# Fewer plain gate/up tiles before the seven-product path in both feed-forward blocks, with the preparation work for that path rescheduled

A Trainium2 kernel in Tile, reviewed for correctness before it was run.

## The reference

~~~python
import jax
import jax.numpy as jnp
from jax import lax
import numpy as np
D_MODEL = 1024
BATCH = 1
SEQ = 512
DEPTH = 1
HEAD_DIM = 64
NSA_HEADS = 8
NSA_KV_GROUPS = 2
NSA_CMP_BLOCK = 32
NSA_CMP_STRIDE = 16
NSA_CMP_HIDDEN = 128
NSA_SEL_BLOCK = 64
NSA_SEL_TOPK = 16
NSA_WINDOW = 512
WIN_QBLOCK = 128
NSA_QUERY_CHUNK = 32
MOBA_HEADS = 8
MOBA_BLOCK = 256
MOBA_TOPK = 3
MOBA_QUERY_CHUNK = 16
D_FF = 2816
PLE_DIM = 256
RMS_EPS = 1e-6
NEG_INF = -1e30
TINY = 1e-30
FORCE_SCORE = 1e9
NSA_WIDTH = NSA_HEADS * HEAD_DIM
NSA_KV_WIDTH = NSA_KV_GROUPS * HEAD_DIM
MOBA_WIDTH = MOBA_HEADS * HEAD_DIM
IN_SPLITS = (NSA_WIDTH,) + (NSA_KV_WIDTH,) * 6 + (3 * NSA_HEADS,) + (MOBA_WIDTH,) * 3 + (D_MODEL, D_MODEL)
IN_WIDTH = sum(IN_SPLITS)
kernel_name = "nsa_moba_macaron_hybrid"
def _rmsnorm(x, g):
    xf = x.astype(jnp.float32)
    y = xf * lax.rsqrt(jnp.mean(xf * xf, axis=-1, keepdims=True) + RMS_EPS)
    return (y * g.astype(jnp.float32)).astype(x.dtype)
def _swiglu(x, w1, w3, w2):
    return (jax.nn.silu(x @ w1) * (x @ w3)) @ w2
def _softmax_stats(s, mask):
    s = jnp.where(mask, s.astype(jnp.float32), NEG_INF)
    m = jnp.max(s, axis=-1, keepdims=True)
    e = jnp.where(mask, jnp.exp(s - m), 0.0)
    return e, m, jnp.sum(e, axis=-1, keepdims=True)
def _masked_softmax(s, mask):
    e, _, l = _softmax_stats(s, mask)
    return e / jnp.maximum(l, TINY)
def _alibi_slopes():
    n = NSA_HEADS + MOBA_HEADS
    slopes = jnp.exp2(-8.0 * (jnp.arange(n, dtype=jnp.float32) + 1.0) / n)
    return slopes[0::2], slopes[1::2]
def _nsa_attention(q, k_cmp, v_cmp, k_slc, v_slc, k_win, v_win, gate_logits,
                   cmp_pos_k, cmp_w1_k, cmp_w2_k, cmp_pos_v, cmp_w1_v, cmp_w2_v, slopes):
    B, S = q.shape[0], q.shape[1]
    G, Hg, hd = NSA_KV_GROUPS, NSA_HEADS // NSA_KV_GROUPS, HEAD_DIM
    scale = hd ** -0.5
    qg = q.reshape(B, S, G, Hg, hd).transpose(0, 2, 3, 1, 4)
    k_cmp, v_cmp, k_slc, v_slc, k_win, v_win = [t.transpose(0, 2, 1, 3) for t in
                                                (k_cmp, v_cmp, k_slc, v_slc, k_win, v_win)]
    sl = slopes.reshape(G, Hg)
    t_pos = jnp.arange(S)
    n_c = (S - NSA_CMP_BLOCK) // NSA_CMP_STRIDE + 1
    blk_idx = np.arange(n_c)[:, None] * NSA_CMP_STRIDE + np.arange(NSA_CMP_BLOCK)[None, :]
    def compress(t, pos, w1, w2):
        blocks = t[:, :, blk_idx] + pos
        flat = blocks.reshape(B, G, n_c, NSA_CMP_BLOCK * hd)
        return jax.nn.gelu(flat @ w1) @ w2
    kc = compress(k_cmp, cmp_pos_k, cmp_w1_k, cmp_w2_k)
    vc = compress(v_cmp, cmp_pos_v, cmp_w1_v, cmp_w2_v)
    c_end = jnp.arange(n_c) * NSA_CMP_STRIDE + NSA_CMP_BLOCK - 1
    dist_c = t_pos[:, None] - c_end[None, :]
    s_c = (jnp.einsum('bghtd,bgcd->bghtc', qg, kc).astype(jnp.float32) * scale
           - sl[:, :, None, None] * dist_c.astype(jnp.float32))
    p_c = _masked_softmax(s_c, dist_c >= 0)
    o_cmp = jnp.einsum('bghtc,bgcd->bghtd', p_c.astype(vc.dtype), vc)
    n_sel = S // NSA_SEL_BLOCK
    c_start_np = np.arange(n_c) * NSA_CMP_STRIDE
    c_end_np = c_start_np + NSA_CMP_BLOCK - 1
    s_start_np = np.arange(n_sel) * NSA_SEL_BLOCK
    s_end_np = s_start_np + NSA_SEL_BLOCK - 1
    overlap = ((c_start_np[:, None] <= s_end_np[None, :]) &
               (c_end_np[:, None] >= s_start_np[None, :])).astype(np.float32)
    imp = jnp.einsum('bghtc,cj->bgtj', p_c, jnp.asarray(overlap))
    blk = jnp.arange(n_sel)[None, :]
    cur = (t_pos // NSA_SEL_BLOCK)[:, None]
    causal = blk * NSA_SEL_BLOCK <= t_pos[:, None]
    forced = (blk == 0) | (blk == cur) | (blk == cur - 1)
    imp = jnp.where(causal, jnp.where(forced, FORCE_SCORE, imp), NEG_INF)
    k_top = min(NSA_SEL_TOPK, n_sel)
    _, sel_idx = lax.top_k(imp, k_top)
    k_blk = k_slc.reshape(B, G, n_sel, NSA_SEL_BLOCK, hd)
    v_blk = v_slc.reshape(B, G, n_sel, NSA_SEL_BLOCK, hd)
    C = NSA_QUERY_CHUNK
    nq = S // C
    q_ch = qg.reshape(B, G, Hg, nq, C, hd).transpose(3, 0, 1, 2, 4, 5)
    i_ch = sel_idx.reshape(B, G, nq, C, k_top).transpose(2, 0, 1, 3, 4)
    t_ch = t_pos.reshape(nq, C)
    b_ix = jnp.arange(B)[:, None, None, None]
    g_ix = jnp.arange(G)[None, :, None, None]
    n_keys = k_top * NSA_SEL_BLOCK
    def sel_chunk(args):
        qc, ic, tc = args
        kg = k_blk[b_ix, g_ix, ic].reshape(B, G, C, n_keys, hd)
        vg = v_blk[b_ix, g_ix, ic].reshape(B, G, C, n_keys, hd)
        kpos = (ic[..., None] * NSA_SEL_BLOCK + jnp.arange(NSA_SEL_BLOCK)).reshape(B, G, C, n_keys)
        dist = tc[:, None] - kpos
        s = (jnp.einsum('bghcd,bgcnd->bghcn', qc, kg).astype(jnp.float32) * scale
             - sl[None, :, :, None, None] * dist.astype(jnp.float32)[:, :, None])
        p = _masked_softmax(s, (dist >= 0)[:, :, None])
        return jnp.einsum('bghcn,bgcnd->bghcd', p.astype(vg.dtype), vg)
    o_sel = lax.map(sel_chunk, (q_ch, i_ch, t_ch))
    o_sel = o_sel.transpose(1, 2, 3, 0, 4, 5).reshape(B, G, Hg, S, hd)
    WB = WIN_QBLOCK
    nwb = S // WB
    nw = NSA_WINDOW // WB
    def windows(t):
        tp = jnp.pad(t, ((0, 0), (0, 0), (nw * WB, 0), (0, 0))).reshape(B, G, nwb + nw, WB, hd)
        return jnp.concatenate([tp[:, :, i:i + nwb] for i in range(nw + 1)], axis=3)
    kw = windows(k_win).transpose(2, 0, 1, 3, 4)
    vw = windows(v_win).transpose(2, 0, 1, 3, 4)
    q_blocks = qg.reshape(B, G, Hg, nwb, WB, hd).transpose(3, 0, 1, 2, 4, 5)
    qpos = jnp.arange(nwb)[:, None] * WB + jnp.arange(WB)[None, :]
    kpos_w = jnp.arange(nwb)[:, None] * WB - nw * WB + jnp.arange((nw + 1) * WB)[None, :]
    def win_block(args):
        qb, kb, vb, qp, kp = args
        dist = qp[:, None] - kp[None, :]
        mask = (dist >= 0) & (dist < NSA_WINDOW) & (kp[None, :] >= 0)
        s = (jnp.einsum('bghqd,bgkd->bghqk', qb, kb).astype(jnp.float32) * scale
             - sl[None, :, :, None, None] * dist.astype(jnp.float32))
        p = _masked_softmax(s, mask)
        return jnp.einsum('bghqk,bgkd->bghqd', p.astype(vb.dtype), vb)
    o_win = lax.map(win_block, (q_blocks, kw, vw, qpos, kpos_w))
    o_win = o_win.transpose(1, 2, 3, 0, 4, 5).reshape(B, G, Hg, S, hd)
    g = jax.nn.sigmoid(gate_logits.astype(jnp.float32)).transpose(0, 2, 3, 1, 4)
    o = g[..., 0:1] * o_cmp + g[..., 1:2] * o_sel + g[..., 2:3] * o_win
    return o.transpose(0, 3, 1, 2, 4).reshape(B, S, NSA_WIDTH).astype(q.dtype)
def _moba_attention(q, k, v, slopes):
    B, S, H, hd = q.shape
    L = MOBA_BLOCK
    nb = -(-S // L)
    S_pad = nb * L
    scale = hd ** -0.5
    q, k, v = [jnp.pad(t.transpose(0, 2, 1, 3), ((0, 0), (0, 0), (0, S_pad - S), (0, 0)))
               for t in (q, k, v)]
    t_pos = jnp.arange(S_pad)
    k_blk = k.reshape(B, H, nb, L, hd)
    v_blk = v.reshape(B, H, nb, L, hd)
    q_blk = q.reshape(B, H, nb, L, hd)
    rel = jnp.arange(L)[:, None] - jnp.arange(L)[None, :]
    s_own = (jnp.einsum('bhnqd,bhnkd->bhnqk', q_blk, k_blk).astype(jnp.float32) * scale
             - slopes[None, :, None, None, None] * rel.astype(jnp.float32))
    e_own, m_own, l_own = _softmax_stats(s_own, rel >= 0)
    o_own = jnp.einsum('bhnqk,bhnkd->bhnqd', e_own, v_blk.astype(jnp.float32)).reshape(B, H, S_pad, hd)
    m_own = m_own.reshape(B, H, S_pad, 1)
    l_own = l_own.reshape(B, H, S_pad, 1)
    k_sel = min(MOBA_TOPK, nb - 1)
    if k_sel > 0:
        k_mean = jnp.mean(k_blk.astype(jnp.float32), axis=3)
        gs = jnp.einsum('bhtd,bhnd->bhtn', q.astype(jnp.float32), k_mean)
        cur = t_pos // L
        past = jnp.arange(nb)[None, :] < cur[:, None]
        gs = jnp.where(past, gs, NEG_INF)
        _, idx = lax.top_k(gs, k_sel)
        valid = idx < cur[:, None]
        C = MOBA_QUERY_CHUNK
        nq = S_pad // C
        q_ch = q.reshape(B, H, nq, C, hd).transpose(2, 0, 1, 3, 4)
        i_ch = idx.reshape(B, H, nq, C, k_sel).transpose(2, 0, 1, 3, 4)
        v_ch = valid.reshape(B, H, nq, C, k_sel).transpose(2, 0, 1, 3, 4)
        t_ch = t_pos.reshape(nq, C)
        b_ix = jnp.arange(B)[:, None, None, None]
        h_ix = jnp.arange(H)[None, :, None, None]
        n_keys = k_sel * L
        def sel_chunk(args):
            qc, ic, vc, tc = args
            kg = k_blk[b_ix, h_ix, ic].reshape(B, H, C, n_keys, hd)
            vg = v_blk[b_ix, h_ix, ic].reshape(B, H, C, n_keys, hd)
            kpos = (ic[..., None] * L + jnp.arange(L)).reshape(B, H, C, n_keys)
            mask = jnp.broadcast_to(vc[..., None], (B, H, C, k_sel, L)).reshape(B, H, C, n_keys)
            dist = (tc[:, None] - kpos).astype(jnp.float32)
            s = (jnp.einsum('bhcd,bhcnd->bhcn', qc, kg).astype(jnp.float32) * scale
                 - slopes[None, :, None, None] * dist)
            e, m, l = _softmax_stats(s, mask)
            return jnp.einsum('bhcn,bhcnd->bhcd', e, vg.astype(jnp.float32)), m, l
        o_s, m_s, l_s = lax.map(sel_chunk, (q_ch, i_ch, v_ch, t_ch))
        o_s, m_s, l_s = [a.transpose(1, 2, 0, 3, 4).reshape(B, H, S_pad, a.shape[-1]) for a in (o_s, m_s, l_s)]
        m_tot = jnp.maximum(m_own, m_s)
        a_own = jnp.exp(m_own - m_tot)
        a_s = jnp.exp(m_s - m_tot)
        o = (o_own * a_own + o_s * a_s) / (l_own * a_own + l_s * a_s)
    else:
        o = o_own / l_own
    return o[:, :, :S].transpose(0, 2, 1, 3).reshape(B, S, H * hd).astype(k.dtype)
def _layer(h, p_i, ffn1_norm, ffn1_w1, ffn1_w3, ffn1_w2, mix_norm, w_in,
           cmp_pos_k, cmp_w1_k, cmp_w2_k, cmp_pos_v, cmp_w1_v, cmp_w2_v,
           w_up_nsa, w_up_moba, w_out, ffn2_norm, ffn2_w1, ffn2_w3, ffn2_w2,
           ple_norm, w_ple_gate, w_ple):
    B, S = h.shape[0], h.shape[1]
    h = h + 0.5 * _swiglu(_rmsnorm(h, ffn1_norm), ffn1_w1, ffn1_w3, ffn1_w2)
    u = _rmsnorm(h, mix_norm)
    z = u @ w_in
    offs = np.cumsum((0,) + IN_SPLITS)
    parts = [z[..., int(offs[i]):int(offs[i + 1])] for i in range(len(IN_SPLITS))]
    q_n = parts[0].reshape(B, S, NSA_HEADS, HEAD_DIM)
    kv_n = [t.reshape(B, S, NSA_KV_GROUPS, HEAD_DIM) for t in parts[1:7]]
    g_n = parts[7].reshape(B, S, NSA_KV_GROUPS, NSA_HEADS // NSA_KV_GROUPS, 3)
    q_m, k_m, v_m = [t.reshape(B, S, MOBA_HEADS, HEAD_DIM) for t in parts[8:11]]
    gate_a, gate_b = parts[11], parts[12]
    slopes_n, slopes_m = _alibi_slopes()
    y_n = _nsa_attention(q_n, kv_n[0], kv_n[1], kv_n[2], kv_n[3], kv_n[4], kv_n[5], g_n,
                         cmp_pos_k, cmp_w1_k, cmp_w2_k, cmp_pos_v, cmp_w1_v, cmp_w2_v, slopes_n) @ w_up_nsa
    y_m = _moba_attention(q_m, k_m, v_m, slopes_m) @ w_up_moba
    mixed = jax.nn.sigmoid(gate_a) * y_n + jax.nn.sigmoid(gate_b) * y_m
    h = h + mixed @ w_out
    h = h + 0.5 * _swiglu(_rmsnorm(h, ffn2_norm), ffn2_w1, ffn2_w3, ffn2_w2)
    gate_p = jax.nn.sigmoid(_rmsnorm(h, ple_norm) @ w_ple_gate)
    h = h + gate_p * (p_i @ w_ple).astype(h.dtype)
    return h
def setup_inputs(seed: int = 0) -> dict:
    key = jax.random.key(seed)
    ks = iter(jax.random.split(key, 40))
    def nrm(shape, scale):
        return jax.random.normal(next(ks), shape, jnp.float32) * scale
    def gain(shape):
        return 1.0 + nrm(shape, 0.02)
    L, D, F = DEPTH, D_MODEL, D_FF
    cmp_in = NSA_CMP_BLOCK * HEAD_DIM
    return {
        "x": nrm((BATCH, SEQ, D), 1.0),
        "p": nrm((L, BATCH, SEQ, PLE_DIM), 1.0),
        "ffn1_norm": gain((L, D)),
        "ffn1_w1": nrm((L, D, F), D ** -0.5),
        "ffn1_w3": nrm((L, D, F), D ** -0.5),
        "ffn1_w2": nrm((L, F, D), F ** -0.5),
        "mix_norm": gain((L, D)),
        "w_in": nrm((L, D, IN_WIDTH), D ** -0.5),
        "cmp_pos_k": nrm((L, NSA_CMP_BLOCK, HEAD_DIM), 0.1),
        "cmp_w1_k": nrm((L, cmp_in, NSA_CMP_HIDDEN), cmp_in ** -0.5),
        "cmp_w2_k": nrm((L, NSA_CMP_HIDDEN, HEAD_DIM), NSA_CMP_HIDDEN ** -0.5),
        "cmp_pos_v": nrm((L, NSA_CMP_BLOCK, HEAD_DIM), 0.1),
        "cmp_w1_v": nrm((L, cmp_in, NSA_CMP_HIDDEN), cmp_in ** -0.5),
        "cmp_w2_v": nrm((L, NSA_CMP_HIDDEN, HEAD_DIM), NSA_CMP_HIDDEN ** -0.5),
        "w_up_nsa": nrm((L, NSA_WIDTH, D), NSA_WIDTH ** -0.5),
        "w_up_moba": nrm((L, MOBA_WIDTH, D), MOBA_WIDTH ** -0.5),
        "w_out": nrm((L, D, D), D ** -0.5),
        "ffn2_norm": gain((L, D)),
        "ffn2_w1": nrm((L, D, F), D ** -0.5),
        "ffn2_w3": nrm((L, D, F), D ** -0.5),
        "ffn2_w2": nrm((L, F, D), F ** -0.5),
        "ple_norm": gain((L, D)),
        "w_ple_gate": nrm((L, D, D), D ** -0.5),
        "w_ple": nrm((L, PLE_DIM, D), PLE_DIM ** -0.5),
        "final_norm": gain((D,)),
    }
def reference(x, p, ffn1_norm, ffn1_w1, ffn1_w3, ffn1_w2, mix_norm, w_in,
              cmp_pos_k, cmp_w1_k, cmp_w2_k, cmp_pos_v, cmp_w1_v, cmp_w2_v,
              w_up_nsa, w_up_moba, w_out, ffn2_norm, ffn2_w1, ffn2_w3, ffn2_w2,
              ple_norm, w_ple_gate, w_ple, final_norm):
    h = x
    for i in range(DEPTH):
        h = _layer(h, p[i], ffn1_norm[i], ffn1_w1[i], ffn1_w3[i], ffn1_w2[i], mix_norm[i], w_in[i],
                   cmp_pos_k[i], cmp_w1_k[i], cmp_w2_k[i], cmp_pos_v[i], cmp_w1_v[i], cmp_w2_v[i],
                   w_up_nsa[i], w_up_moba[i], w_out[i], ffn2_norm[i], ffn2_w1[i], ffn2_w3[i], ffn2_w2[i],
                   ple_norm[i], w_ple_gate[i], w_ple[i])
    return _rmsnorm(h, final_norm)
_drawn_inputs = setup_inputs
def setup_inputs(seed=0):
    import zlib
    import numpy as np
    out = dict(_drawn_inputs(seed))
    spreads = {}
    factors = {'ffn1_norm': 6.888,
     'mix_norm': 7.796,
     'cmp_pos_k': 8.0,
     'cmp_pos_v': 28.592,
     'ffn2_norm': 8.0,
     'ple_norm': 64.0,
     'final_norm': 8.131,
     'w_ple_gate': 3.683}
    for name, (base, spread) in spreads.items():
        noise = np.random.default_rng([zlib.crc32(name.encode()), seed]).standard_normal(out[name].shape)
        drawn = base * np.exp(spread * noise) if base else spread * noise
        out[name] = jnp.asarray(drawn.astype(out[name].dtype))
    for name, factor in factors.items():
        out[name] = (out[name] * factor).astype(out[name].dtype)
    return out
~~~

## The kernel before

This version passed the check below.

Parts that the change does not touch are left out, as marked.

~~~python
from contextlib import ExitStack
import concourse.bass as bass
import concourse.tile as tile
from concourse import mybir
from concourse.masks import make_identity
from concourse._compat import with_exitstack
F32 = mybir.dt.float32
F32R = mybir.dt.float32r
AF = mybir.ActivationFunctionType
ALU = mybir.AluOpType
AX = mybir.AxisListType
P = 128
S = 512
D = 1024
KD = D // P
FF = 2816
NF = FF // P
BIG = 1e30
EPS = 1e-6
NC_BLK = 31
PLAIN = {"a": 6, "b": 5}
class Weights:
    def __init__(self, nc, pools, units, ahead, split):
        self.nc, (self.raw, self.hl) = nc, pools
        self.units, self.ahead, self.nsplit = units, ahead, split
        self.loaded, self.parts, self.at = {}, {}, 0
        self.n_load = self.n_split = 0
        self.out_pool = None
        self.hi_on_pool = set()
        self.pieces = 2
        self.limit = len(units)
    def _load(self):
        u = self.n_load
        ap = self.units[u][1]
        t = self.raw.tile([P, 1024], F32, tag="raw", name=f"raw{u}")
        w = ap.shape[-1]
        if u >= self.pieces:
            self.nc.sync.dma_start(t[:, :w], ap)
        self.loaded[u] = (t, w)
        self.n_load += 1
    def load_piece(self, u, a, b):
        while self.n_load <= u:
            self._load()
        self.nc.sync.dma_start(self.loaded[u][0][:, a:b], self.units[u][1][:, a:b])
    def _split(self):
        u = self.n_split
        while self.n_load <= u:
            self._load()
        t, w = self.loaded.pop(u)
        nc = self.nc
        if len(self.units[u]) > 2:
            hl = self.out_pool.tile([P, 2, 1024], F32R, tag=f"whl{u}", name=f"whl{u}")
        else:
            hl = self.hl.tile([P, 2, 1024], F32R, tag="whl", name=f"whl{u}")
        src, hi, lo = t[:, :w], hl[:, 0, :w], hl[:, 1, :w]
        key = self.units[u][0]
        if key[0] == "wgate":
            both = hl.rearrange("p z c -> p (z c)")[:, :2 * w].rearrange("p (k z c) -> p z k c", z=2, c=24)
            src, hi, lo = src.rearrange("p (k c) -> p k c", c=24), both[:, 0], both[:, 1]
        early = key[0] == "win" and key[1] < 7
        if key[0] in self.hi_on_pool and not early:
            nc.gpsimd.tensor_scalar(hi, src, 1.0, 0.0, op0=ALU.mult, op1=ALU.add)
        else:
            nc.scalar.activation(hi, src, AF.Copy)
        nc.vector.tensor_sub(lo, src, hi.bitcast(F32))
        self.parts[u] = hl
        self.n_split += 1
    def split_piece(self, u, a, b, hl):
        t = self.loaded[u][0]
        self.nc.gpsimd.tensor_scalar(hl[:, 0, a:b], t[:, a:b], 1.0, 0.0, op0=ALU.mult, op1=ALU.add)
        self.nc.vector.tensor_sub(hl[:, 1, a:b], t[:, a:b], hl[:, 0, a:b].bitcast(F32))
    def skip(self, n):
        for u in range(n):
            self.loaded.pop(u)
        self.n_split = self.at = n
        self._split()
    def get(self, key):
        u = self.at
        assert self.units[u][0] == key, (self.units[u][0], key)
        n = len(self.units)
        while self.n_split <= min(u + self.nsplit, n - 1, self.limit):
            if len(self.units[self.n_split]) > 2 and self.out_pool is None:
                break
            self._split()
        while self.n_load <= min(u + self.ahead, n - 1):
            self._load()
        self.at += 1
        return self.parts.pop(u)
    def take(self, key):
        u = self.at
        assert self.units[u][0] == key and self.n_split == u, (self.units[u][0], key)
        while self.n_load <= min(u + 2, len(self.units) - 1):
            self._load()
        self.at = self.n_split = u + 1
        return self.loaded.pop(u)[0]
@with_exitstack
def tile_hybrid_layer(ctx: ExitStack, tc: tile.TileContext, io, out):
    nc = tc.nc
    PSUM = bass.MemoryType.PSUM
    act, dve, pool, pe = nc.scalar, nc.vector, nc.gpsimd, nc.tensor
    def sbuf(stack, name, bufs=1):
        return stack.enter_context(tc.tile_pool(name=name, bufs=bufs, reuse_waits="tile"))
    cst = sbuf(ctx, "cst")
    hp = sbuf(ctx, "hp")
    up = sbuf(ctx, "up")
    nrm = sbuf(ctx, "nrm", 2)
    wraw = sbuf(ctx, "wraw", 3)
    whl = sbuf(ctx, "whl", 3)
    ps = ctx.enter_context(tc.tile_pool(name="ps", bufs=2, space=PSUM))
    def bank(tag, name):
        return ps.tile([P, 512], F32, tag=tag, name=name, bufs={"s": 3, "po": 1}.get(tag, 2))
    units = []
    for f in range(NF):
        units += [(("w1a", f), io["w1a"][f])]
        if f < PLAIN["a"]:
            units += [(("w3a", f), io["w3a"][f])]
    W2 = [(0, 8), (8, 16), (16, 22)]
    for d in range(KD):
        units += [(("w2a", d, c), io["w2a"][d][:, a * P:b * P]) for c, (a, b) in enumerate(W2)]
    win = lambda t: (("win", t), io["win"][t])
    cw1 = lambda kv, c: (("cw1", kv, c), io["cw1"][kv][c])
    units += [win(0), win(1), (("wgate",), io["wgate"]), win(3), win(4)] + [cw1(0, 0), win(5), cw1(0, 1), win(6), cw1(1, 0), cw1(1, 1), win(7)]
    GA, GB = 23, 31
    n0, n1 = 3, 3
    W0 = [8, 9, 10] + [GA + x for x in range(n0)]
    W1 = [11, 12, 13] + [GA + n0 + x for x in range(n1)]
    W5 = [GA + x for x in range(n0 + n1, KD)]
    fill_order = W0 + W1 + list(range(14, 23)) + W5
    units += [win(t) for t in fill_order]
    for d2 in range(4):
        units += [win(GB + 2 * d2), win(GB + 2 * d2 + 1)]
        units += [(("un", d2), io["wun"][d2]), (("um", d2), io["wum"][d2])]
    units += [(("wo", d), io["wo"][d]) for d in range(KD)]
    for f in range(NF):
        units += [(("w1b", f), io["w1b"][f])]
        if f < PLAIN["b"]:
            units += [(("w3b", f), io["w3b"][f])]
    for d in range(KD):
        units += [(("w2b", d, c), io["w2b"][d][:, a * P:b * P]) for c, (a, b) in enumerate(W2)]
    units += [(("ple", k), io["wple"][k * P:(k + 1) * P, :]) for k in range(2)]
    units += [(("wpg", k), io["wpg"][k * P:(k + 1) * P, :], 1) for k in range(KD)]
    W = Weights(nc, (wraw, whl), units, 4, 2)
    h = [None] * KD
    warm = hp.tile([P, P], F32, tag="h7", name="warm")
    dve.memset(warm, 0.0)
    dummy = cst.tile([P, 1], F32, name="dummy")
    act.activation(dummy, warm[:, 0:1], AF.Copy)
    wb = bank("po", "warm")
    for _ in range(2):
        pe.matmul(wb, lhsT=warm, rhs=warm.unsqueeze(1).to_broadcast([P, 4, P]), start=True, stop=True)
    gain = cst.tile([P, 4, KD], F32, name="gain")
    act.dma_start(gain, io["gains"])
    W.hi_on_pool = {"win"}
    for k in range(KD):
        h[k] = hp.tile([P, S], F32, tag=f"h{k}", name=f"h{k}")
        nc.sync.dma_start(h[k], io["xT"][:, k, :])
        if k % 2 == 0:
            for u in range(2):
                W.load_piece(u, k * P, k * P + 256)
    ident = cst.tile([P, P], F32, name="ident")
    make_identity(nc, ident)
    ones = cst.tile([P, P], F32, name="ones")
    pool.memset(ones, 1.0)
    eps = cst.tile([P, 1], F32, name="eps")
    pool.memset(eps, EPS)
    uh, ul = [None] * KD, [None] * KD
    ssum, last_part = [None], [None]
    def scaled(d, n, squares=True):
        uh[d] = up.tile([P, S], F32R, tag=f"uh{d}", name=f"uh{n}_{d}")
        ul[d] = up.tile([P, S], F32R, tag=f"ul{d}", name=f"ul{n}_{d}")
        g = gain[:, n, d:d + 1]
        last_part[0] = act.activation(uh[d], h[d], AF.Identity, scale=g)
        dve.scalar_tensor_tensor(ul[d], h[d], g, uh[d].bitcast(F32), op0=ALU.mult, op1=ALU.subtract)
        if squares:
            add_squares(d, n)
    def add_squares(d, n):
        if d == 0:
            ssum[0] = nrm.tile([P, S], F32, tag="ssum", bufs=1, name=f"ssum{n}")
            act.activation(ssum[0], h[d], AF.Square)
        else:
            sq = nrm.tile([P, S], F32, tag="sq", name=f"sq{n}_{d}")
            act.activation(sq, h[d], AF.Square)
            dve.tensor_add(ssum[0], ssum[0], sq)
    def norm_rows(n):
# ... lines 185 to 187 left out
        c = nrm.tile([P, 8], F32, tag="rc", bufs=1, name=f"rc{n}")
# ... lines 189 to 193 left out
        r = nrm.tile([P, S], F32, tag="R", bufs=1, name=f"R{n}")
# ... lines 195 to 204 left out
    def ffn_seven(sfx, n, PLAIN, again, first=None):
# ... lines 206 to 213 left out
        H = S // 2
        Q = D // 2
        def parts(t, src):
            act.activation(t[:, 0], src, AF.Copy)
            dve.tensor_sub(t[:, 1], src, t[:, 0].bitcast(F32))
        def gate(f, b1, b3):
            t1 = tp.tile([P, S], F32, tag="t1", name=f"t1{sfx}{f}")
            dve.tensor_mul(t1, b1, R)
            act.activation(t1, t1, AF.Silu)
            if f < PLAIN - 1:
                t3 = tp.tile([P, S], F32, tag="t3", name=f"t3{sfx}{f}")
            else:
                t3 = gf[f] = home(f)
            dve.tensor_mul(t3, b3, R)
            dve.tensor_mul(t3, t3, t1)
            if f < PLAIN - 1:
                ghl[f] = gp.tile([P, 2, S], F32R, tag=f"g{f}", name=f"g{sfx}{f}")
                parts(ghl[f], t3)
        def home(f):
            j = f - (PLAIN - 1)
            if j < 2 * KD:
                return up.tile([P, S], F32, tag=("uh", "ul")[j // KD] + str(j % KD), name=f"gf{sfx}{f}")
            return hp.tile([P, S], F32, tag=f"h{j - 2 * KD}", name=f"gf{sfx}{f}")
        lo_, hi_ = slice(0, H), slice(H, S)
        f11, f13, f2, f42 = [], [], [], []
        form = {
            "b11": lambda k, z: f11[k][:, z],
            "t1": lambda k, z: f13[k][:, z, lo_],
            "t3": lambda k, z: f13[k][:, z, hi_],
            "b21": lambda k, z: f2[k][:, z, lo_],
            "b22": lambda k, z: f2[k][:, z, hi_],
            "t4": lambda k, z: f42[k][:, z, lo_],
            "t2": lambda k, z: f42[k][:, z, hi_],
        }
        def form_tiles():
            t = fp.tile([P, 4, 2, H], F32R, tag="fa", name="f11")
            f11.extend(t[:, k] for k in range(4))
            for to, c in ((f13, "b"), (f2, "c"), (f42, "d")):
                for x in range(2):
                    t = fp.tile([P, 2, 2, S], F32R, tag=f"f{c}{x}", name=f"f{c}{x}")
                    to.extend(t[:, k] for k in range(2))
        def normal(d):
            dve.scalar_tensor_tensor(h[d], h[d], gain[:, n - 1, d:d + 1], R, op0=ALU.mult, op1=ALU.mult)
        def forms(k):
            if not f11:
                form_tiles()
            a, b = h[k], h[k + 4]
            parts(f11[k], a[:, lo_])
            parts(f2[k], b)
            dve.tensor_sub(a[:, lo_], a[:, lo_], a[:, hi_])
            dve.tensor_sub(a[:, hi_], a[:, hi_], b[:, hi_])
            dve.scalar_tensor_tensor(b[:, hi_], a[:, lo_], -1.0, b[:, hi_], op0=ALU.mult, op1=ALU.subtract)
            dve.tensor_add(b[:, lo_], b[:, lo_], b[:, hi_])
            parts(f13[k], a)
            parts(f42[k], b)
        raw1, raws, sums, s2h, A, B, L, x1, u2, c1, c2, ba, bb, bd = ({} for _ in range(14))
        def load_sums(f):
            if f >= NF:
                return
            t = sums[f] = sp.tile([P, 2, Q], F32, tag="s13", name=f"s13{f}")
            nc.sync.dma_start(t[:, 0], w1[f][:, 0:Q])
            nc.sync.dma_start(t[:, 1], w3[f][:, Q:D])
            pool.dma_start(t, w3[f][:, 0:Q].unsqueeze(1).to_broadcast([P, 2, Q]), accum_op=ALU.add)
        def load_last(f):
            if f >= NF:
                return
            t = raws[f] = sp.tile([P, 2, Q], F32, tag="lr", name=f"lr{f}")
            nc.sync.dma_start(t[:, 1], w3[f][:, Q:D])
        def prep_s2(f):
            t = hp.tile([P, Q], F32, tag=f"h{6 + f % 2}", name=f"s2{f}")
            dve.tensor_add(t, sums[f][:, 1], raw1[f][:, 0:Q])
            s2h[f] = sp.tile([P, 2, Q], F32R, tag="s2h", name=f"s2h{f}")
            act.activation(s2h[f][:, 0], t, AF.Copy)
            dve.tensor_add(raws[f][:, 0], t, raw1[f][:, Q:D])
            dve.tensor_sub(s2h[f][:, 1], t, s2h[f][:, 0].bitcast(F32))
        def high(to, f, src, name):
            t = to[f] = W.hl.tile([P, 2, 1024], F32R, tag="whl", name=f"{name}{f}")
            act.activation(t[:, 0], src, AF.Copy)
        def low(t, src):
            dve.tensor_sub(t[:, 1], src, t[:, 0].bitcast(F32))
        def flat(t):
            return t.rearrange("p a c -> p (a c)")
        def prod(b, w, c0, kind, first):
            fm = form[kind]
            for k in range(4):
                c = slice(c0 + k * P, c0 + (k + 1) * P)
                for wz, z in ((0, 0), (0, 1), (1, 0)):
                    pe.matmul(b, lhsT=w[:, wz, c], rhs=fm(k, z), start=(first and k == 0 and wz + z == 0),
                              stop=(k == 3 and wz == 1), skip_group_check=not first)
        def finish_t(f):
            t = hp.tile([P, H], F32, tag="h5", name=f"t{f}")
            dve.tensor_add(t, bb[f], x1[f])
            c2[f] = tp.tile([P, S], F32, tag="t3", name=f"c2{f}")
            dve.tensor_sub(c2[f][:, hi_], bd[f], t)
        def finish_c12(f):
            dve.tensor_add(c1[f][:, hi_], bb[f], x1[f])
            act.activation(c1[f][:, hi_], c1[f][:, hi_], AF.Silu)
        def finish_c21(f):
            dve.tensor_sub(c2[f][:, lo_], bd[f], u2[f])
            gf[f] = home(f)
            dve.tensor_mul(gf[f], c2[f], c1[f])
        late = iter(range(PLAIN - 1, NF))
        def convert(m, pool_, tag):
            for x in range(m):
                f = next(late, None)
                if f is None:
                    return
                if x == 0:
                    t = pool_.tile([P, m, 2, S], F32R, tag=tag, name=f"g{sfx}{tag}")
                ghl[f] = t[:, x]
                parts(ghl[f], gf[f])
        def up_first(b1, b3):
            ws = [fp.tile([P, 2, 1024], F32R, tag=t, name=f"whl{u}") for u, t in enumerate(("fa", "fb0"))]
            odd = sp.tile([P, S], F32, tag="s2h", name="odd")
            ssum[0] = nrm.tile([P, S], F32, tag="ssum", bufs=1, name="ssum0")
            sqs = []
            with tc.manual_schedule():
                for k in range(KD):
                    if k % 2 == 0:
                        W.split_piece(0, k * P, k * P + 256, ws[0])
                    scaled(k, first, False)
                    if k % 2 == 0:
                        W.split_piece(1, k * P, k * P + 256, ws[1])
                    c = slice(k * P, (k + 1) * P)
                    for b, w in zip((b1, b3), ws):
                        mm3(b, w[:, :, c], uh[k], ul[k], k == 0, k == KD - 1)
                    if k % 2 == 0:
                        sq2 = sp.tile([P, 2, S], F32, tag=("s13", "lr")[k // 4], name=f"sq0_{k}")
                    act.activation(sq2[:, k % 2], h[k], AF.Square)
                    sqs.append(sq2[:, k % 2])
                    if k == 5:
                        pool.tensor_add(odd, sqs[1], sqs[3])
                act.activation(dummy, eps, AF.Sqrt)
                pool.tensor_add(odd, odd, sqs[5])
                pool.tensor_add(odd, odd, sqs[7])
                W.skip(2)
                for k in range(2, KD, 2):
                    dve.tensor_add(ssum[0], sqs[0] if k == 2 else ssum[0], sqs[k])
                W._split()
                dve.tensor_add(ssum[0], ssum[0], odd)
        W.limit = W.at + 2 * PLAIN - 1
        last = R = None
        todo = [lambda d=d: normal(d) for d in (0, 4, 1, 5, 2, 6, 3, 7)], *([lambda k=k: forms(k)] for k in range(4))
        todo = list(todo)
        for f in range(PLAIN):
            b1, b3 = bank("mm", f"p1{sfx}{f}"), bank("s", f"p3{sfx}{f}")
            if first is not None and f == 0:
                up_first(b1, b3)
            else:
                for b, key in ((b1, "w1"), (b3, "w3")):
                    w = W.get((key + sfx, f))
                    for k in range(KD):
                        c = slice(k * P, (k + 1) * P)
                        mm3(b, w[:, :, c], uh[k], ul[k], k == 0, k == KD - 1)
                    if R is None:
                        with tc.issue_after(last_mm[0].ins):
                            R = norm_rows(sfx)
            if last is not None:
                gate(*last)
            last = (f, b1, b3)
            if R is not None and todo:
                for x in todo.pop(0):
                    x()
            if f == PLAIN - 2:
                for x in range(2):
                    load_sums(PLAIN + x)
                    load_last(PLAIN + x)
        raw1[PLAIN] = W.take(("w1" + sfx, PLAIN))
        high(A, PLAIN, raw1[PLAIN], "wa")
        low(A[PLAIN], raw1[PLAIN])
        prep_s2(PLAIN)
        gate(*last)
        with tc.manual_schedule():
            for f in range(PLAIN, NF + 1):
                now, old, end = f < NF, f > PLAIN, f == NF - 1
                if now:
                    ba[f] = bank("mm", f"pa{sfx}{f}")[:, :H]
                    prod(ba[f], A[f], 0, "b11", True)
                if old and now:
                    finish_t(f - 1)
                    low(L[f - 1], flat(raws[f - 1]))
                    load_last(f + 1)
                if now:
                    high(B, f, flat(sums[f]), "wb")
                    low(B[f], flat(sums[f]))
                    load_sums(f + 2)
                    xu = hp.tile([P, 2, H], F32, tag=f"h{3 + f % 2}", name=f"xu{f}")
                    x1[f], u2[f] = xu[:, 0], xu[:, 1]
                    act.activation(x1[f], ba[f], AF.Copy)
                    bb[f] = bank("s", f"pb{sfx}{f}")[:, :H]
                    prod(bb[f], s2h[f], 0, "t2", True)
                    prod(ba[f], A[f], Q, "b21", False)
                    dve.tensor_add(u2[f], bb[f], x1[f])
                if old:
                    prod(bb[f - 1], L[f - 1], 0, "b22", False)
                if now:
                    c1[f] = tp.tile([P, S], F32, tag="t1", name=f"c1{f}")
                    act.activation(c1[f][:, lo_], ba[f], AF.Silu)
                    if end:
                        high(L, f, flat(raws[f]), "wl")
                        low(L[f], flat(raws[f]))
                        convert(1, sp, "s13")
                    else:
                        raw1[f + 1] = W.take(("w1" + sfx, f + 1))
                        high(A, f + 1, raw1[f + 1], "wa")
                        low(A[f + 1], raw1[f + 1])
                    bd[f] = bank("t", f"pd{sfx}{f}")[:, :H]
                    prod(bd[f], B[f], 0, "t3", True)
                    if end:
                        prod(bb[f], B[f], Q, "t1", False)
                if old:
                    finish_c12(f - 1)
                if end:
                    finish_t(f)
                elif now:
                    prep_s2(f + 1)
                if old:
                    prod(bd[f - 1], L[f - 1], Q, "t4", False)
                if now and not end:
                    prod(bb[f], B[f], Q, "t1", False)
                if old:
                    finish_c21(f - 1)
                if end:
                    W.limit = len(W.units)
                    W._split()
                    convert(1, sp, "s13")
                    convert(1, sp, "lr")
                    convert(2, fp, "fa")
                elif now:
                    high(L, f, flat(raws[f]), "wl")
            W._split()
            convert(2, fp, "fb0")
            convert(2, fp, "fb1")
            W._split()
            for x in "cd":
                convert(2, fp, f"f{x}0")
                convert(2, fp, f"f{x}1")
            for tag in ("lr", "s2h", "s2h"):
                convert(1, sp, tag)
            for d in range(KD):
                h[d] = hp.tile([P, S], F32, tag=f"h{d}", name=f"hq{d}")
                pool.dma_start(h[d], again[:, d, :])
        for d in range(KD):
            b = bank("t", f"p2{sfx}{d}")
            for c, (a, e) in enumerate(W2):
                w = W.get(("w2" + sfx, d, c))
                for f in range(a, e):
                    s = slice((f - a) * P, (f - a + 1) * P)
                    mm3(b, w[:, :, s], ghl[f][:, 0], ghl[f][:, 1], f == 0, f == NF - 1)
            dve.scalar_tensor_tensor(h[d], b, 0.5, h[d], op0=ALU.mult, op1=ALU.add)
            scaled(d, n)
        st.close()
    ffn_seven("a", 1, PLAIN["a"], io["xT"], 0)
    hs = nc.dram_tensor("h_spill", (P, KD, S), F32).ap()
    for d in range(KD):
        act.dma_start(hs[:, d, :], h[d])
    mx = ExitStack()
    op_ = sbuf(mx, "o")
    mc = sbuf(mx, "mc")
    at = ExitStack()
    Rm = [None]
    def proj(key, name, tag="mm"):
        w = W.get(("win", key))
        b = bank(tag, name)
        for k in range(KD):
            c = slice(k * P, (k + 1) * P)
            mm3(b, w[:, :, c], uh[k], ul[k], k == 0, k == KD - 1)
            yield
        return b
    kp = sbuf(at, "kv", 2)
    qp = sbuf(at, "q", 4)
    cp = sbuf(at, "cmp", 2)
    tmp = sbuf(at, "tmp", 2)
    pp = sbuf(at, "p", 3)
    ptp = sbuf(at, "pt", 3)
    sm = sbuf(at, "sm", 4)
    def q_tile(t, name):
        b = yield from proj(t, name)
        qf = tmp.tile([P, S], F32, tag="f", name=name + "f")
        dve.scalar_tensor_tensor(qf, b, -0.125, Rm[0], op0=ALU.mult, op1=ALU.mult)
        q = qp.tile([P, 2, S], F32R, tag="q", name=name)
        for a in range(2):
            r, o = slice(64 * a, 64 * a + 64), slice(64 - 64 * a, 128 - 64 * a)
            act.activation(q[r, a], qf[r], AF.Copy)
            dve.tensor_sub(q[o, a], qf[r], q[r, a].bitcast(F32))
        return q
    def k_tile(t, name):
        b = yield from proj(t, name)
        kf = tmp.tile([P, S], F32, tag="f", name=name + "f")
        dve.tensor_mul(kf, b, Rm[0])
        kk = kp.tile([P, 2, 2, S], F32R, tag="k", name=name)
        for a in range(2):
            r, o = slice(64 * a, 64 * a + 64), slice(64 - 64 * a, 128 - 64 * a)
            act.activation(kk[r, a, 0], kf[r], AF.Copy)
            dve.tensor_sub(kk[r, a, 1], kf[r], kk[r, a, 0].bitcast(F32))
            pool.dma_start(kk[o, a], kk[r, a])
        return kk
    def v_tile(t, name):
        b = yield from proj(t, name)
        vf = tmp.tile([P, S], F32, tag="f", name=name + "f")
        dve.tensor_mul(vf, b, Rm[0])
        v = kp.tile([P, 4, 2, P], F32R, tag="v", name=name)
        yield
        yield
        tb = bank("t", name + "t")
        for j in range(4):
            pe.transpose(tb[:, j * P:(j + 1) * P], vf[:, j * P:(j + 1) * P], ident)
        src = tb.rearrange("p (j a d) -> p j a d", j=4, a=2)
        act.activation(v[:, :, :, 0:64], src, AF.Copy)
        dve.tensor_sub(v[:, :, :, 64:128], src, v[:, :, :, 0:64].bitcast(F32))
        return v
    ga = [None] * KD
    def ga_tile(d):
        b = yield from proj(GA + d, f"ga{d}")
        ga[d] = hp.tile([P, S], F32, tag=f"h{d}", name=f"ga{d}")
        dve.tensor_mul(ga[d], b, Rm[0])
    def drain(gen):
        while True:
            try:
                next(gen)
            except StopIteration as e:
                return e.value
    dist = mc.tile([P, S], F32, name="dist")
    pool.iota(dist, pattern=[[-1, S]], base=384, channel_multiplier=1, allow_small_or_imprecise_dtypes=True)
    pool.affine_select(out=dist, in_=dist, pattern=[[-1, S]], compare_op=ALU.is_ge, fill=BIG, base=384, channel_multiplier=1)
    distc = mc.tile([P, 4, 32], F32, name="distc")
    pool.iota(distc, pattern=[[P, 4], [-16, 32]], base=-31, channel_multiplier=1, allow_small_or_imprecise_dtypes=True)
    pool.affine_select(out=distc, in_=distc, pattern=[[P, 4], [-16, 32]], compare_op=ALU.is_ge, fill=BIG, base=-31, channel_multiplier=1)
    rmask = mc.tile([P, 4], F32, name="rmask")
    pool.memset(rmask, 1.0)
    pool.affine_select(out=rmask, in_=rmask, pattern=[[P, 4]], compare_op=ALU.is_ge, fill=0.0, base=-31, channel_multiplier=1)
    hmask = mc.tile([P, 4], F32, name="hmask")
# ... lines 546 to 548 left out
    pos = mc.tile([P, 2, 32], F32, name="pos")
    pool.dma_start(pos, io["pos"])
    cw2 = mc.tile([P, 2, P], F32, name="cw2")
# ... lines 552 to 554 left out
    bias = [hp.tile([P, 4, 4, 32], F32, tag=f"h{6 + g}", name=f"bc{g}") for g in range(2)]
# ... lines 556 to 558 left out
    def slope_tile(slope, name):
        t = sm.tile([P, S], F32, tag="sd", name=name, bufs=2)
        pool.tensor_scalar(t, dist, slope, 1.0, op0=ALU.mult, op1=ALU.mult)
        return t
    def cmp_in(kv, b):
        f = hp.tile([P, S], F32, tag=f"h{4 + kv}", name=f"cf{kv}")
# ... lines 565 to 567 left out
        xa = ptp.tile([P, 2, 8, 2, 32], F32, tag="pt", name=f"xa{kv}")
# ... lines 569 to 576 left out
    def cmp_parts(kv, xa):
        x = kp.tile([P, 16, 2, 64], F32R, tag="k", name=f"x{kv}")
# ... lines 579 to 582 left out
    def cmp_hidden(kv, x):
        b = bank("mm", f"ch{kv}")
        for c in range(2):
            w = W.get(("cw1", kv, c))
            for j in range(8):
                pe.matmul(b[:, :256], lhsT=x[:, c * 8 + j].rearrange("p a c -> p (a c)"), rhs=w[:, :, j * P:(j + 1) * P],
                          start=(c == 0 and j == 0), stop=(c == 1 and j == 7))
            if c == 0:
                yield
        e = cp.tile([64, 2, P], F32, tag="he", name=f"he{kv}", bufs=1)
# ... lines 593 to 599 left out
        hid = cp.tile([P, 64], F32, tag="hid", name=f"hid{kv}")
        act.activation(hid, tb[:, :64], AF.Copy)
        return hid
    gts = mc.tile([P, 4, 24], F32, name="gates")
    kc = mc.tile([P, 2, 2, 32], F32R, name="kc")
    vcz = mc.tile([P, 2, 4, P], F32R, name="vcz")
    def cmp_finish(hk, hv):
# ... lines 607 to 611 left out
        hr = cp.tile([P, 2, 4, 32], F32, tag="hr", name="hr", bufs=1)
# ... lines 613 to 616 left out
        vf = tmp.tile([P, 2, 4, 64], F32, tag="f", name="vcf")
# ... lines 618 to 621 left out
    def cmp_scores(g, q):
        s = tmp.tile([P, 16, 32], F32, tag="f", name=f"cp{g}")
# ... lines 624 to 637 left out
        mn = sm.tile([P, 16], F32, tag="cmn", name=f"cmn{g}")
# ... lines 639 to 641 left out
        l = sm.tile([P, 16], F32, tag="cl", name=f"cl{g}")
# ... lines 643 to 656 left out
    JG = [(0, 0, 4), (1, 0, 3), (2, 0, 2), (3, 2, 1)]
    last_exp = [None]
    class Branch:
# ... lines 660 to 663 left out
        def stats(self):
            self.p = [None] * 4
            self.mn = sm.tile([P, 4], F32, tag="mn", name=self.name + "mn")
            self.l = sm.tile([P, 4], F32, tag="l", name=self.name + "l")
        def soft(self, i, b):
            w = (i + 1) * P
            p = self.p[i] = pp.tile([P, w], F32, tag=f"p{i}", name=f"{self.name}p{i}")
# ... lines 671 to 673 left out
        def scores(self, i):
            if i == 3 and self.p is None:
                self.stats()
            w = (i + 1) * P
            if self.p[i] is None:
                b = bank("s", f"{self.name}s{i}")
                q = self.q[:, i * P:(i + 1) * P]
                if i == 0 and self.pair is not None:
                    self.pair.stats()
                    for z in range(2):
# ... lines 684 to 689 left out
            if i == 0:
                dve.reciprocal(self.l, self.l)
                if self.gate is not None:
                    dve.tensor_mul(self.l, self.l, gts[:, :, self.gate])
                for ii in (3, 2, 1, 0):
                    pool.tensor_scalar(self.p[ii], self.p[ii], self.l[:, ii:ii + 1], 1.0, op0=ALU.mult, op1=ALU.mult)
        def probs(self, x):
# ... lines 697 to 702 left out
            t = ptp.tile([P, 2, S], F32R, tag="pt", name=f"{n}pt{x}")
# ... lines 704 to 710 left out
        def values(self, x):
            head = self.head
            if x == 0 and self.first:
                head["po"] = bank("po", head["name"] + "po")
            po = head["po"]
            js = [0] if x == 0 else [1] if x == 1 else [2, 3]
            for j in js:
                for z in range(2):
                    pe.matmul(po[:, j * P:], lhsT=self.v[:, j, :], rhs=self.pt[j][:, z],
                              start=(self.first and j == 0 and z == 0), stop=(self.last and self.cmp is None and j == 3 and z == 1))
            if x == 2 and self.last:
                if self.cmp is not None:
                    vc, pc = self.cmp
                    for z in range(2):
# ... lines 725 to 727 left out
                t = tmp.tile([P, S], F32, tag="f", name=head["name"] + "e")
                act.activation(t[r], po[q], AF.Copy)
                dve.tensor_add(o[r], po[r], t[r])
    o_n = [op_.tile([P, S], F32, tag=f"on{t}", name=f"on{t}") for t in range(4)]
    o_m = [op_.tile([P, S], F32, tag=f"om{t}", name=f"om{t}") for t in range(4)]
# ... lines 733 to 737 left out
    for k in range(KD):
        for z, a in enumerate((uh[k], ul[k])):
            pe.matmul(bg[0:48], lhsT=wg_[:, 48 * k:48 * k + 48], rhs=a, start=(k == 0 and z == 0), stop=(k == KD - 1 and z == 1))
    xak = cmp_in(0, bk)
    xav = cmp_in(1, bv)
    gf = tmp.tile([48, S], F32, tag="f", name="gf")
# ... lines 744 to 791 left out
    def chunks(tiles):
        return sum((9 if t[:2] == "cs" else 1) if isinstance(t, str) else 9 + (2 if t in (6, 10) or (11 <= t < 23 and (t - 11) % 3 == 2) else 0) for t in tiles)
    class Fill:
        def __init__(self, tiles, slots, front=0):
            self.gen, self.n, self.slots, self.done, self.k = filler(tiles), chunks(tiles), slots, 0, 0
            self.front = front
        def __call__(self):
            self.k += 1
            want = self.front * min(self.k, 8) // 8 + (self.n - self.front) * self.k // self.slots
            while self.done < want:
                next(self.gen, None)
                self.done += 1
# ... lines 804 to 807 left out
    def step(br, fill):
        old = hist.pop(0)
        hist.append(br)
        if br is not None:
            br.scores(3)
        fill()
        if old is not None:
            old.probs(0)
        if br is not None:
            br.scores(2)
        fill()
        if old is not None:
            old.probs(1)
        if br is not None:
            br.scores(1)
        if old is not None:
            old.values(0)
        fill()
        if old is not None:
            old.probs(2)
        if br is not None:
            br.scores(0)
        if old is not None:
            old.values(1)
        fill()
        if old is not None:
            old.values(2)
    def nsa_group(g, q, kk, v, pc, fill, at_end=None):
# ... lines 836 to 844 left out
    pcs = [cp.tile([P, 2, S], F32R, tag="pc", name=f"pc{g}") for g in range(2)]
# ... lines 846 to 860 left out
    def gb_tile(d):
        b = yield from proj(GB + d, f"gb{d}")
        t = (dnp[0] if d else op_).tile([P, S], F32, tag="gb", name=f"gb{d}")
# ... lines 864 to 877 left out
    for t in range(8):
        oh.append(dp.tile([P, S], F32R, tag=f"oh{t}", name=f"oh{t}"))
        ol.append(dp.tile([P, S], F32R, tag=f"ol{t}", name=f"ol{t}"))
# ... lines 881 to 892 left out
    for d2 in range(4):
# ... lines 894 to 903 left out
        for e in range(2):
# ... lines 905 to 909 left out
            mh.append(dp.tile([P, S], F32R, tag=f"mh{d}", name=f"mh{d}"))
            ml.append(dp.tile([P, S], F32R, tag=f"ml{d}", name=f"ml{d}"))
            split2(mh[d], ml[d], t)
            h[d] = hp.tile([P, S], F32, tag=f"h{d}", name=f"hr{d}")
            act.dma_start(h[d], hs[:, d, :])
    hs2 = nc.dram_tensor("h_spill2", (P, KD, S), F32).ap()
# ... lines 916 to 927 left out
    pThl = pTp.tile([P, 2, 2, S], F32R, name="pThl")
    ptr = ExitStack()
    pT = sbuf(ptr, "pT").tile([P, 2, S], F32, name="pT")
# ... lines 931 to 933 left out
    ptr.close()
    ffn_seven("b", 3, PLAIN["b"], hs2)
    rp = sbuf(ctx, "wres")
    lp = sbuf(ctx, "pl", 2)
    hn_p = sbuf(ctx, "hn")
    fg = hn_p.tile([P, D], F32, name="fg")
# ... lines 940 to 942 left out
    hn = [hn_p.tile([P, D], F32, tag=f"hn{i}", name=f"hn{i}") for i in range(4)]
    pl = [hn_p.tile([P, D], F32, tag=f"pl{i}", name=f"plv{i}") for i in range(4)]
# ... lines 945 to 959 left out
    rn = hn_p.tile([P, 8], F32, name="rn")
# ... lines 961 to 969 left out
    fin = hn_p.tile([P, 4, 8], F32, name="fin")
    for i in range(4):
# ... lines 972 to 974 left out
        for e, (c0, c1) in enumerate(parts):
# ... lines 976 to 982 left out
            gt = lp.tile([P, 512], F32, tag="gt", name=f"gt{i}{e}")[:, :n]
            last_sig = act.activation(gt, b, AF.Sigmoid, scale=rn[:, 2 * i:2 * i + 1])
            if i == 3 and e == 2:
                with tc.issue_after(last_sig.ins):
                    act.activation(fin[:, 0, 5:6], eps, AF.Sqrt)
# ... lines 988 to 990 left out
            dve.tensor_mul(hn[i][:, c], hn[i][:, c], fg[:, c])
            if e < len(parts) - 1:
                dve.scalar_tensor_tensor(ss, fin[:, i, e:e + 1], 1.0 / D, ss if e else eps, op0=ALU.mult, op1=ALU.add)
        act.activation(r, fin[:, i, e:e + 1], AF.Sqrt, bias=ss, scale=1.0 / D)
# ... lines 995 to 999 left out
def _layout(inputs):
# ... lines 1001 to 1003 left out
    L = {}
# ... lines 1005 to 1034 left out
def kernel(**inputs):
# ... lines 1036 to 1039 left out
    L = _layout(inputs)
    nc = _bacc.Bacc("TRN2", target_bir_lowering=False, num_devices=1)
    arrays, io = {}, {}
    for name, a in L.items():
        arrays[f"in_{name}"] = a
        io[name] = nc.dram_tensor(f"in_{name}", a.shape, _mybir.dt.from_np(a.dtype), kind="ExternalInput").ap()
    out = nc.dram_tensor("out_0", (S, D), F32, kind="ExternalOutput").ap()
# ... lines 1047 to 1051 left out
~~~

## The change

Each feed-forward block computes its first `PLAIN` tiles of w1 and w3 directly and the rest with a seven-multiplication (Winograd) scheme over 2×2 blocks. The change lowers `PLAIN` from 6 to 5 in the first block and from 5 to 4 in the second, so one more tile per block costs seven products instead of eight. With one plain tile fewer there are fewer slots for normalising `h` and building the block sums. The work list is therefore drained by a `while` that catches up early, so that every form is ready when the plain tiles end.

~~~diff
--- before.py
+++ after.py
@@ -17,9 +17,9 @@
 NF = FF // P
 BIG = 1e30
 EPS = 1e-6
 NC_BLK = 31
-PLAIN = {"a": 6, "b": 5}
+PLAIN = {"a": 5, "b": 4}
 class Weights:
     def __init__(self, nc, pools, units, ahead, split):
         self.nc, (self.raw, self.hl) = nc, pools
         self.units, self.ahead, self.nsplit = units, ahead, split
@@ -370,9 +370,9 @@
                             R = norm_rows(sfx)
             if last is not None:
                 gate(*last)
             last = (f, b1, b3)
-            if R is not None and todo:
+            while R is not None and len(todo) >= PLAIN - f:
                 for x in todo.pop(0):
                     x()
             if f == PLAIN - 2:
                 for x in range(2):
~~~

## The check

The check is the build for the chip, then a run in the instruction-level simulator with its race detector on. The run must end, and the outputs must be finite and agree with the reference within bounds. The ways it can end:

A. it passes
B. a data race: two accesses to the same memory (SBUF, PSUM or DRAM) that nothing orders, a PSUM bank conflict among them
C. a semaphore race: a wait that different increments can meet, or an increment or clear that is not ordered with a wait and can change what the wait sees
D. deadlock or hang: instructions wait on each other for ever, whether the build finds the cycle, the simulator stops, or the run times out
E. NaN or inf turns up in an output or on the way
F. wrong values: finite, but they differ from the reference by more than the check allows
G. a read of memory that was never written or still holds another tile's data, or an access out of bounds
H. the build refuses the kernel: no space, an operand or instruction that the hardware rules do not allow, or a check of the builder such as low-precision accumulation
I. the chip stops the program with an error

## The review, before the run

**Draining of `todo` (first risk).** The list has five entries: one of eight `normal(d)` calls, then `forms(0..3)`. All must run before the first `prod`.
- Block a: `R` is None at f=0 because `up_first` takes that trip. At f=1, 5>=4 pops the normals and 4>=4 pops `forms(0)`. Trips f=2, 3 and 4 pop one each (3>=3, 2>=2, 1>=1).
- Block b: `R` exists at f=0, where 5>=4 and 4>=4 pop two. Trips f=1, 2 and 3 pop one each.
- Both end empty, and 0 >= 1 is false, so there is no pop from an empty list. The old `if` would have left `forms(3)` out.

**Earlier `forms(0)`.** In block a it now falls in f=1, and `form_tiles` takes "fa" and "fb0", which held the split weights of `up_first`. Those were last read by f=0 matmuls, and tile release orders the reuse. Both shapes hold 2048 elements per partition. `normal` overwrites `h[d]` only after `R`, which depends on every square. The readers in `scaled` and, in block b, the spill DMA are ordinary tracked write-after-read cases.

**Weight stream.** `units` is built from `PLAIN`, so one w3 unit disappears per block.
- In block a the plain units are 0..9 and `W.limit` = 0+10-1 = 9. After the last `get`, `n_split` is 10, and `take(("w1a", 5))` at unit 10 meets its assertion.
- In block b the two units split ahead of time lie below at+7.
- The `get` at unit 9 requests raw unit 13 while 10, 11 and 12 hold the three slots. It waits for unit 10, which `prep_s2(5)` frees. The `sums` and `raws` that this needs were requested at f=3, so there is no cycle. The same pattern held before, relative to `PLAIN`.

**Homes of the gated tiles.** `j = f - (PLAIN - 1)` runs 0..17 in block a (last two in h0, h1) and 0..18 in block b (h0, h1, h2). h2 is new in this role. The loop's other scratch is `xu` in h3/h4, `finish_t` in h5 and `s2` in h6/h7, so nothing collides. The old `h[2]` is last read in `forms(2)`. The reload `pool.dma_start(h[d], again...)` stands after all conversions.

**Conversion capacity.** `late` yields 18 tiles in block a and 19 in block b. Places: 1+1+1+2 in the last trip, 4 in fb, 8 in fc/fd, then lr, s2h, s2h, which makes 20. Block b reaches one "s2h" slot for the first time. The tile is `[P, 1, 2, S]`, 4 KiB per partition, equal to the `[P, 2, Q]` of `s2h`, and its last matmul reader is already issued. This is the place that deserves the least trust, and it closes.

**Parity.** The h3/h4 and h6/h7 alternation starts on the other parity. The last f is still 21, and each starting parity already ran in the other block.

**PSUM.** The bank tags add up to eight and are unchanged. `ba`, `bb` and `bd` each occupy a whole bank, with `start` only on the first product. That matches the Trainium skill's "PSUM — Partial Sum Buffer": a group's first matmul clears the flags of its bank, and later ones accumulate.

**Algebra for the extra tile.** The forms are B11, B21, B22 and negated T1..T4. The weight forms are w1, w3₁, w1₀+w3₀, w3₀+w3₁ and the two sums in `prep_s2`. Working them through gives `c1` = w1·h and `c2` = w3·h with no sign change in the stored weights, so the layout need not know `PLAIN`. `normal` applies `R` in advance, so skipping `R` there is right.

**Numerics.** Operands keep the hi/lo three-product form, and 17 and 18 of 22 tiles use the scheme against 16 and 17. The extra rounding is slight. No selection is delicate: eight selection blocks are all chosen, and MoBA has one past block.

**Space.** `gp` needs one g tile fewer per block.

Chances: A 93, B 1, C 0.5, D 1.5, E 0.5, F 1.5, G 1, H 1, I 0.

Forecast: A.

## The result

The version passed the check. It also gave the right result on a Trainium2 chip.

## An earlier try

An earlier version of this change read memory that it had not written, or went out of bounds:

~~~text
RuntimeError: Attempt to read data for sbuf tensor f11_432 (id: 68) accessed memory that's potentially conflicting with
  - whl0_134 (line 326, id: 22)
~~~

From that version to this one:

~~~diff
--- before.py
+++ after.py
@@ -365,19 +365,19 @@
                     for k in range(KD):
                         c = slice(k * P, (k + 1) * P)
                         mm3(b, w[:, :, c], uh[k], ul[k], k == 0, k == KD - 1)
                     if R is None:
                         with tc.issue_after(last_mm[0].ins):
                             R = norm_rows(sfx)
             if last is not None:
                 gate(*last)
             last = (f, b1, b3)
-            if R is not None and todo:
+            while R is not None and len(todo) >= PLAIN - f:
                 for x in todo.pop(0):
                     x()
             if f == PLAIN - 2:
                 for x in range(2):
                     load_sums(PLAIN + x)
                     load_last(PLAIN + x)
         raw1[PLAIN] = W.take(("w1" + sfx, PLAIN))
         high(A, PLAIN, raw1[PLAIN], "wa")
         low(A[PLAIN], raw1[PLAIN])
~~~

## Which parts matter

Each of these was run through the same check:

- the change without its part at lines 21 to 21 (from `PLAIN = {"a": 6, "b": 5}`) of the kernel before: passed the check
- the change without its part at lines 374 to 374 (from `if R is not None and todo:`) of the kernel before: read memory that it had not written, or went out of bounds ("RuntimeError: Attempt to read data for sbuf tensor f11_432 (id: 68) accessed memory that's potentially conflicting with /   - whl0_134 (line 326, id: 22)")

## Why

**Draining the work list.** `todo` has five entries: one with eight `normal(d)` calls, then `forms(0)` to `forms(3)`. `R` is still `None` at f=0 in block a, because `up_first` takes that trip and skips the `norm_rows` line. Block b gets `R` at f=0.

The old `if R is not None and todo:` pops one entry per trip. With `PLAIN` 6 and 5 that gave exactly five popping trips per block, with no slack. With 5 and 4 it gives four, so `forms(3)` never runs.

The new condition, `while R is not None and len(todo) >= PLAIN - f:`, counts out as follows.
- Block a: two pops at f=1 (5>=4, 4>=4), then one each at f=2, 3 and 4.
- Block b: two pops at f=0 (5>=4, 4>=4), then one each at f=1, 2 and 3.
- `PLAIN - f` is at least 1 inside the loop, so an empty list is never popped.

Two runs decide this. The earlier try had the smaller `PLAIN` and the old `if`. It stopped with "sbuf tensor f11_432 (id: 68) accessed memory that's potentially conflicting with" `whl0_134`. The change without its part at line 374 is the same code and fails the same way.

The names fit. `f11` has tag "fa", the slot that `up_first` gave to `whl0`. `prod(ba[f], A[f], 0, "b11", True)` reads `f11[k]` for k up to 3, and only `forms(3)` writes `f11[3]`. Those bytes still belonged to `whl0`. `up_first` runs only in block a, so the reported read is block a's.

The change without line 21 passes. With 6 and 5 the `while` pops exactly what the `if` popped.

Two small slips would break it (not run). With `>` in place of `>=`, block a pops one entry at each of f=1 to 4 and loses `forms(3)` again. Without the `R is not None` test, block a would run `normal` at f=0 with no `R`.

**Early reuse of "fa" and "fb0".** `forms(0)` moves from f=2 to f=1 in block a. The last readers of the split weights there are the f=0 matmuls, and the slot release orders the new writes after them. The passing run, with the race detector on, agrees.

**Weight stream.** `W.limit = W.at + 2 * PLAIN - 1` is 9 in block a, so ten units are split and `take` finds `n_split == u` at unit 10. A limit left at 11, its value with `PLAIN` 6, would trip that assertion (not run).

**Homes and conversion places.** `j = f - (PLAIN - 1)` ends at 17 in block a (tag h1) and 18 in block b (tag h2). `xu` starts at h3. `late` yields 18 and 19 tiles, and the `convert` calls offer 5 + 4 + 8 + 3 = 20. Block b has one place spare. A `PLAIN` of 2 would yield 21 and leave one `ghl[f]` unset (not run).

**PSUM.** `ba`, `bb` and `bd` each hold one group in a bank, and only the group's first matmul has `start`. The change leaves this alone.

**Not settled.** No run shows whether block b alone would fail under the old `if`; the count says it also loses `forms(3)`. No timing is shown, so the gain from one more seven-product tile per block is open. The left-out lines were not checked here.

## On a chip

For this version the question is closed as far as one report goes: it also gave the right result on a Trainium2 chip. What the earlier try would do on a chip was not run; the simulator refused this read of bytes that still belonged to another tile, and nothing shown says that a chip would refuse it.

## The review in hindsight

The forecast was right, and the deciding step came first. The review counted the pops per trip for both blocks and wrote "The old `if` would have left `forms(3)` out." The earlier try and the run without line 374 fit that, in block a. The review also named "fa" as the slot that held the split weights of `up_first`, which is the pair of tiles in the tool message.

It named conversion capacity as the place deserving the least trust. The place count of 20 against 18 and 19 holds, and by that count a `PLAIN` of 2 would leave one tile without a place. The runs show that the draining condition was a place where this change could fail, and the review treated it as its first risk.

The review did not count out the new condition with the old `PLAIN`. Doing so shows that the `while` reproduces the old schedule there, which the run without line 21 supports.

## What to carry to other kernels

When a trip count is lowered, list every piece of work handed out one per trip and count trips against entries, including trips where a guard holds the work back. Here five entries met four usable trips, and the lost one left part of a tile unwritten. A condition that compares the remaining work with the remaining trips can adjust itself; check its first usable trip and its last. Then recount what else the constant sets, such as limits, slot tags and the places for later conversions.
